# A change to a kernel

A Trainium2 kernel in Tile. Each change is traced through the code before it is run; then its result is given, and at the end why.

## The inputs

From the reference program:

~~~python
D_MODEL = 1024
BATCH = 1
SEQ = 256
DEPTH = 2
CHUNK = 64
EPS = 1e-6
CONV_CH = D_MODEL // 2
CONV_WIDTH = 31
GLA_HEADS = 4
GLA_DK = D_MODEL // 16
GLA_DV = D_MODEL // 8
GLA_GATE_RANK = 16
GLA_GATE_TAU = 16.0
FOX_HEADS = 16
FOX_HD = D_MODEL // FOX_HEADS
Q_BLOCK = 128
PEER_HEADS = 8
PEER_NKEYS = 128
PEER_N = PEER_NKEYS * PEER_NKEYS
PEER_QDIM = 256
PEER_TOPK = 16
PEER_TOKEN_BLOCK = 128
EVEN_IN = 2 * CONV_CH + 2 * GLA_HEADS * GLA_DK + 2 * GLA_HEADS * GLA_DV + GLA_GATE_RANK
ODD_IN = 3 * FOX_HEADS * FOX_HD + FOX_HEADS
DEPTH_2 = 1
N_Q_HEADS = 8
N_KV_HEADS = 2
HEAD_DIM = 64
Q_GROUP = N_Q_HEADS // N_KV_HEADS
ATT_WIDTH = N_Q_HEADS * HEAD_DIM
KV_WIDTH = N_KV_HEADS * HEAD_DIM
WINDOW = 128
ATT_BLOCK = 128
SGU_WIDTH = D_MODEL // 2
SGU_GROUPS = 8
SGU_GROUP_DIM = SGU_WIDTH // SGU_GROUPS
SGU_CHUNK = 128
N_BRANCHES = 2
IN_WIDTH = ATT_WIDTH + 2 * KV_WIDTH + 2 * SGU_WIDTH + N_BRANCHES * D_MODEL
D_FF = 256 * ((8 * D_MODEL // 3 + 255) // 256)
def setup_inputs(seed=0):
    out = dict(first_inputs(seed))
    for name, value in second_inputs(seed + 1).items():
        if name != "x":
            out[name + "_2"] = value
    return out
def setup_inputs(seed=0):
    import zlib
    import numpy as np
    out = dict(_drawn_inputs(seed))
    spreads = {}
    factors = {'ev_conv_ln_b': 4.533,
     'ev_gate_b': 2.918,
     'od_q_norm_g': 4.445,
     'od_k_norm_g': 4.658,
     'ffn_norm': 3.79,
     'q_norm_2': 8.0,
     'k_norm_2': 8.0,
     'sinks_2': 115.264,
     'sgu_norm_2': 5.371,
     'conv_b_2': 4.786,
     'b_s_2': 3.157,
     'ffn_norm_2': 2.836}
    for name, (base, spread) in spreads.items():
        noise = np.random.default_rng([zlib.crc32(name.encode()), seed]).standard_normal(out[name].shape)
        drawn = base * np.exp(spread * noise) if base else spread * noise
        out[name] = jnp.asarray(drawn.astype(out[name].dtype))
    for name, factor in factors.items():
        out[name] = (out[name] * factor).astype(out[name].dtype)
    return out
~~~

## The kernel

This version passes the check below. Parts that the changes do not touch are left out, as marked.

~~~python
from collections import deque
from contextlib import ExitStack
import numpy as np
import concourse.bass as bass
import concourse.tile as tile
from concourse import mybir
from concourse._compat import with_exitstack
F32 = mybir.dt.float32
F32R = mybir.dt.float32r
BF16 = mybir.dt.bfloat16
I32 = mybir.dt.int32
U32 = mybir.dt.uint32
AF = mybir.ActivationFunctionType
OP = mybir.AluOpType
AX = mybir.AxisListType
PSUM = bass.MemoryType.PSUM
P = 128
S = 256
D = 1024
KD = 8
EPS = 1e-6
NEG = -1e30
# ... lines 23 to 26 left out
NCH = 128
# ... lines 28 to 33 left out
def _cols(v):
    return np.asarray(v).reshape(-1, P).T
def _blk_t(w):
    c = w.shape[1] // P
    return w.reshape(KD, P, c, P).transpose(2, 1, 0, 3).reshape(c, P, KD * P)
def _layout_cols():
    names = [("ev_norm", 8), ("od_norm", 8), ("ffn0", 8), ("ffn1", 8), ("mix2", 8), ("ffn2", 8),
             ("convw", 4 * CONVW), ("convb", 4), ("lng", 4), ("lnb", 4), ("glag", 1),
             ("odq", 1), ("odk", 1), ("q2", 1), ("k2", 1), ("sinks", 8),
             ("cw2", 3 * NUP), ("cb2", NUP), ("fgb", 16)]
    off, at = {}, 0
# ... lines 45 to 49 left out
def _head_perm():
    order = []
    for i in range(4):
        for h in (i, i + 4):
            order.extend(range(h * 64, (h + 1) * 64))
    return np.array(order)
def _constants():
    i = np.arange(P)
    ident = np.eye(P, dtype=np.float32)
    ones = np.ones((P, P), np.float32)
    bd64 = (i[:, None] // 64 == i[None, :] // 64).astype(np.float32)
    upper = (i[:, None] <= i[None, :]).astype(np.float32)
    tri64 = upper * bd64 / 16.0
    iota = np.broadcast_to(i.astype(np.float32), (P, P))
    causal = np.where(i[:, None] >= i[None, :], 0.0, NEG).astype(np.float32)
    lm = []
    for half in LEVELS:
        blk = i // (2 * half)
        second = (i // half) % 2
        lm.append(((blk[:, None] == blk[None, :]) & (second[:, None] == 0) & (second[None, :] == 1)))
    lm.append(i[:, None] == i[None, :])
    lmask = np.stack(lm, 1).astype(np.float32).reshape(P, 7 * P)
    qi = i[:, None]
    kj = np.arange(2 * P)[None, :]
    dist = qi + P - kj
# ... lines 75 to 88 stand in the diff
    for a in range(16):
        for b in range(16):
            if (a + 1) * (b + 1) <= 16:
                out.append((a, b))
    return out
assert len(_pairs()) == NCAND
def host_layout(v):
    v = {k: np.asarray(x) for k, x in v.items()}
    o = dict(_constants())
    o["xT"] = v["x"][0].reshape(S, KD, P).transpose(2, 1, 0)
    def rep(a, n):
        return np.broadcast_to(np.asarray(a).reshape(1, -1), (P, n))
    two = lambda a: np.concatenate([a, a]).reshape(P, 1)
    parts = {
        "ev_norm": _cols(v["ev_norm_mix"][0]), "od_norm": _cols(v["od_norm_mix"][0]),
        "ffn0": _cols(v["ffn_norm"][0]), "ffn1": _cols(v["ffn_norm"][1]),
        "mix2": _cols(v["mix_norm_2"][0]), "ffn2": _cols(v["ffn_norm_2"][0]),
        "convw": v["ev_conv_w"][0].reshape(CONVW, 4, P).transpose(2, 1, 0).reshape(P, 4 * CONVW),
        "convb": _cols(v["ev_conv_b"][0]), "lng": _cols(v["ev_conv_ln_g"][0]),
        "lnb": _cols(v["ev_conv_ln_b"][0]), "glag": _cols(v["ev_gla_norm_g"][0]),
        "odq": two(v["od_q_norm_g"][0]), "odk": two(v["od_k_norm_g"][0]),
        "q2": two(v["q_norm_2"][0]), "k2": two(v["k_norm_2"][0]),
        "sinks": rep(v["sinks_2"][0], 8),
        "cw2": v["conv_w_2"][0].reshape(3, NUP, P).transpose(2, 1, 0).reshape(P, 3 * NUP),
        "cb2": _cols(v["conv_b_2"][0]), "fgb": rep(v["od_fgate_b"][0], 16),
    }
    o["colp"] = np.concatenate([parts[n] for n in COLS], 1)
    o["gw2"] = np.concatenate([v["ev_gate_w2"][0], v["ev_gate_b"]], 0)
    o["sgug"] = rep(v["sgu_norm_2"][0], 512)
    o["wsT"] = v["w_s_2"][0].transpose(2, 0, 1).reshape(P, 8 * P)
    o["bs"] = v["b_s_2"][0].reshape(1, 8 * P)
    w = v["ev_w_in"][0]
    o["glrw"] = w[:, 2560:2576].reshape(KD, P, 16).transpose(1, 0, 2).reshape(P, KD * 16)
    nat = lambda m: m.reshape(4, 2, P, 512).transpose(0, 2, 1, 3).reshape(4, P, D)
    aval, agate = _blk_t(w[:, 0:512]), _blk_t(w[:, 512:1024])
    inter = np.stack([aval, agate], 1).reshape(8, P, D)
    o["s_even"] = np.concatenate([
        inter, _blk_t(w[:, 1280:1536]), _blk_t(w[:, 1024:1280]), nat(w[:, 1536:2048]),
        _blk_t(w[:, 2048:2560]), _blk_t(v["ev_w_out"][0])])
    w = v["od_w_in"][0]
    o["fzw"] = w[:, 3072:3088].reshape(KD, P, 16).transpose(1, 0, 2).reshape(P, KD * 16)
    o["s_odd"] = np.concatenate([
        w[:, 2048:3072].reshape(KD, P, D), _blk_t(w[:, 0:1024]), _blk_t(w[:, 1024:2048]),
        _blk_t(v["od_w_out"][0])])
    for l in range(2):
        o[f"s_wq{l}"] = _blk_t(v["peer_wq"][l])
        o[f"keys{l}"] = v["peer_keys"][l].reshape(16, P, P).transpose(2, 0, 1).reshape(P, 16 * P)
        o[f"s_u{l}"] = v["peer_u"][l].reshape(P, P, KD, P).transpose(1, 3, 2, 0).reshape(NCH, P, D)
        o[f"s_v{l}"] = v["peer_v"][l].reshape(P, P, D).transpose(1, 0, 2)
    w = v["w_in_2"][0]
    hp = _head_perm()
# ... lines 140 to 147 stand in the diff
    o["s_down"] = (v["w_down_2"][0].reshape(NFF, P, KD, P).transpose(2, 0, 1, 3)
                   .reshape(NFF, 8, P, P).transpose(0, 2, 1, 3).reshape(NFF, P, D))
    return {k: np.ascontiguousarray(x) for k, x in o.items()}
STREAM = [("s_even", 28), ("s_wq0", 16), ("s_u0", NCH), ("s_v0", NCH), ("s_odd", 32), ("s_wq1", 16),
          ("s_u1", NCH), ("s_v1", NCH), ("s_mix2", 46), ("s_up", NUP), ("s_down", NFF)]
class Background:
    def __init__(self):
        self.q = deque()
        self.credit = 0.0
    def add(self, gen):
        self.q.append(gen)
    def _one(self):
        try:
            return next(self.q[0])
        except StopIteration:
            self.q.popleft()
            return 0.0
    def run(self, ns):
        if not self.q:
# ... lines 167 to 169 left out
        while self.q and self.credit > 0:
            self.credit -= self._one()
    def drain(self):
        while self.q:
            self._one()
        self.credit = 0.0
class Flow:
    def __init__(self):
        self.active = []
    def add(self, gen):
        self.active.append(gen)
    def step(self):
        self.active = [g for g in self.active if next(g, self) is not self]
    def drain(self):
        while self.active:
            self.step()
class Stream:
    def __init__(self, nc, pool, aps, raw, parts, look):
        self.nc, self.pool, self.aps = nc, pool, aps
        self.raw_n, self.parts_n, self.look = raw, parts, look
        self.raws, self.split = deque(), deque()
        self.i_dma = self.i_split = self.i_use = 0
        self.n = len(aps)
    def _dma(self):
        t = self.pool.tile([P, D], F32, tag="w_raw", name="w_raw", bufs=self.raw_n)
        self.nc.sync.dma_start(t, self.aps[self.i_dma])
        self.raws.append(t)
        self.i_dma += 1
    def _split(self):
        nc = self.nc
        while self.i_dma < min(self.n, self.i_split + self.raw_n):
            self._dma()
        raw = self.raws.popleft()
        hi = self.pool.tile([P, D], F32R, tag="w_hi", name="w_hi", bufs=self.parts_n)
        lo = self.pool.tile([P, D], F32R, tag="w_lo", name="w_lo", bufs=self.parts_n)
        nc.scalar.activation(hi, raw, AF.Copy)
        nc.vector.tensor_sub(lo, raw, hi.bitcast(F32))
        self.split.append((hi, lo))
        self.i_split += 1
    def prime(self):
        while self.i_split < min(self.n, self.i_use + self.look):
            self._split()
    def get(self, held=0):
        self.i_use += 1
        while self.i_split < min(self.n, self.i_use + min(self.look, self.parts_n - 1 - held)):
# ... lines 215 to 217 left out
def body(ctx: ExitStack, tc: tile.TileContext, a, out, phases=(0, 6)):
    nc = tc.nc
    ctx.enter_context(tc.manual_schedule())
    base = ctx.enter_context(tc.tile_pool(name="base", bufs=1))
    ring = ctx.enter_context(tc.tile_pool(name="ring", bufs=1))
    psum = ctx.enter_context(tc.tile_pool(name="psum", bufs=1, space=PSUM))
    def pj(name="pj"):
        return psum.tile([P, 512], F32, tag="pj", name=name, bufs=2)
    def pa(name="pa"):
        return psum.tile([P, 512], F32, tag="pa", name=name, bufs=2)
    def acc(i, name="acc"):
        return psum.tile([P, 512], F32, tag=f"acc{i}", name=f"{name}{i}")
# ... lines 230 to 232 left out
    epst = base.tile([P, 1], F32, name="epst")
# ... lines 234 to 239 left out
    ident, ones, bd64, upper, tri64, iota, causal = [cb[:, i * P:(i + 1) * P] for i in range(7)]
    def col(name, i=0, n=1):
        at, w = COLS[name]
        assert i + n <= w
        return cols[:, at + i:at + i + n]
# ... lines 245 to 250 left out
    flow = Flow()
    def mm(o, l, r, start, stop):
        nc.tensor.matmul(o, l, r, start=start, stop=stop, skip_group_check=True)
    def mm3(o, l, r, start, stop):
        mm(o, l[0], r[0], start, False)
        mm(o, l[0], r[1], False, False)
        mm(o, l[1], r[0], False, stop)
    def split_to(hi, lo, src):
        nc.scalar.activation(hi, src, AF.Copy)
        nc.vector.tensor_sub(lo, src, hi.bitcast(F32))
# ... lines 261 to 263 left out
    def preload(func):
        nc.scalar.activation(scr, epst, func)
    def bcast_rows(o, src):
        nc.tensor.transpose(o, src.to_broadcast([P, P]), ident)
    def norm_h(pool, gain, room=None):
        h = new_h(pool)
        if room is None:
            room = pool.tile([P, KD, S], F32, name="n_room")
        ps = pa("n_ps")
        for k in range(KD):
            nc.scalar.activation(room[:, k], xT[:, k], AF.Square)
            for tb in range(2):
                mm(ps[:, tb:tb + 1], room[:, k, tb * P:(tb + 1) * P], ones[:, 0:1], k + tb == 0, k == KD - 1)
        rs = base.tile([P, 2], F32, name="n_rs", tag="n_rs")
        nc.scalar.activation(rs, ps[:, 0:2], AF.Sqrt, bias=epst, scale=1.0 / D)
        nc.vector.reciprocal(rs, rs)
        rb = pa("n_rb")
        for tb in range(2):
            bcast_rows(rb[:, tb * P:(tb + 1) * P], rs[:, tb:tb + 1])
        if st.i_use == 0:
            st.prime()
        for k in range(KD + 1):
            if k < KD:
                nc.vector.scalar_tensor_tensor(room[:, k], xT[:, k], col(gain, k), rb[:, :S],
                                               op0=OP.mult, op1=OP.mult)
                nc.scalar.activation(h[0][:, k], room[:, k], AF.Copy)
            if k > 0:
                nc.vector.tensor_sub(h[1][:, k - 1], room[:, k - 1], h[0][:, k - 1].bitcast(F32))
        return h
    def proj_t(h, o, ks=tuple(range(KD)), w=None, w_off=0, first=True, last=True):
        if w is None:
            w = st.get()
        for k in ks:
            wk = [t[:, w_off + k * P:w_off + (k + 1) * P] for t in w]
            mm3(o, wk, [t[:, k] for t in h], first and k == ks[0], last and k == ks[-1])
    def out_proj(y, n0=0):
        for n in range(n0, KD):
            ps = pj("wo")
            proj_t(y, ps[:, :S])
            residual(n, ps[:, :S])
            if n == KD - 3:
                preload(AF.Sqrt)
# ... lines 306 to 309 left out
    def residual(n, ps):
        nc.vector.tensor_add(xT[:, n], xT[:, n], ps)
    def even():
        with ExitStack() as es:
            sp = es.enter_context(tc.tile_pool(name="ev", bufs=1))
            tp = es.enter_context(tc.tile_pool(name="ev_t", bufs=2))
# ... lines 316 to 322 left out
            f2 = lambda t: t.rearrange("p a b -> p (a b)")
# ... lines 324 to 331 left out
            vn = sp.tile([P, 2, 512], F32, name="vn")
# ... lines 333 to 339 left out
            def decays():
# ... lines 341 to 355 left out
                zab = tp.tile([P, 512], F32, name="zab", tag="t512")
# ... lines 357 to 408 left out
            flow.drain()
            def levels():
# ... lines 411 to 425 left out
                for half, z in zip(LEVELS, zs):
                    nb = 512 // (2 * half)
                    bb = f2(bT).rearrange("p (b t) -> p b t", t=2 * half)
# ... lines 429 to 455 left out
            flow.drain()
            def states():
                for c in range(3):
                    tb, r = divmod(c, 2)
                    ps = pa("s_ps")
                    for p in range(2):
                        for e in range(2):
                            hd = 2 * p + e
# ... lines 464 to 477 left out
            def inner(hd, tb):
                p, e = divmod(hd, 2)
                pr = slice(e * 64, (e + 1) * 64)
# ... lines 481 to 499 left out
            def head_norm(p):
                ps = pa("o_ps")
                sq = tp.tile([P, 512], F32, name="osq", tag="t512")
# ... lines 503 to 506 left out
                rs = tp.tile([P, 4], F32, name="ors", tag="ors")
# ... lines 508 to 510 left out
                rb = pa("rb")
# ... lines 512 to 522 left out
            def layer_norm():
# ... lines 524 to 535 left out
                sq = sp.tile([P, 4, S], F32, name="csq")
# ... lines 537 to 547 left out
                rb = pa("rs_b")
# ... lines 549 to 559 left out
            for hd in range(4):
# ... lines 561 to 565 left out
                if hd == 2:
                    bg.drain()
# ... lines 568 to 580 left out
            po = [pj("wo") for _ in range(2)]
# ... lines 582 to 584 left out
            flow.drain()
# ... lines 586 to 589 left out
    def peer(l):
        with ExitStack() as es:
            sp = es.enter_context(tc.tile_pool(name=f"pe{l}", bufs=1))
            tp = es.enter_context(tc.tile_pool(name=f"pe_t{l}", bufs=2))
            X = sp.tile([P, NCH, S], F32, name="X")
# ... lines 595 to 624 left out
            def topk(b, tb):
                e, hd = b % 2, b // 2
# ... lines 627 to 697 left out
            def gates():
# ... lines 699 to 718 left out
                def put(t0, g):
                    gt = g.rearrange("p (t c) -> p c t", t=GT)
                    c = done["c"]
                    if c > 0:
                        nc.vector.tensor_mul(X[:, 0:c, t0:t0 + GT], gt[:, 0:c], X[:, 0:c, t0:t0 + GT])
                    if c < NCH:
                        nc.vector.tensor_copy(X[:, c:NCH, t0:t0 + GT], gt[:, c:NCH])
# ... lines 726 to 728 left out
                for s in range(n + 2):
# ... lines 730 to 735 left out
                    yield G_COST
            def score(b):
                ps = pa("sc_ps")
                for tb in range(2):
                    mm(ps[:, tb * P:(tb + 1) * P], qT[:, b, tb * P:(tb + 1) * P], keys[:, b * P:(b + 1) * P],
                       tb == 0, tb == 1)
                nc.scalar.activation(sc[:, b].rearrange("p t n -> p (t n)"), ps[:, :S], AF.Copy)
                for tb in range(2):
                    bg.add(topk(b, tb))
            for b in range(16):
                ps = pj("pq")
                proj_t(h, ps[:, :S])
                nc.scalar.activation(qT[:, b], ps[:, :S], AF.Copy)
# ... lines 749 to 752 left out
            bg.add(route())
            bg.add(gates())
            for c in range(NCH):
                if c >= first_temp:
                    while len(bg.q) > 1:
                        bg._one()
                ps = pj("pu")
                proj_t(h, ps[:, :S])
                td = done["t"]
                if td < S:
                    nc.scalar.activation(X[:, c, td:], ps[:, td:S], AF.Gelu)
                if td > 0:
                    gl = tp.tile([P, S], F32, name="gl", tag="gl")
                    nc.scalar.activation(gl[:, :td], ps[:, :td], AF.Gelu)
                    nc.vector.tensor_mul(X[:, c, :td], X[:, c, :td], gl[:, :td])
                done["c"] = c + 1
                bg.run(U_SLACK)
            bg.drain()
            wq = deque()
            def wsplit(c):
                j = c % KD
                wh, wl = h[0][:, j:j + 2], h[1][:, j:j + 2]
                split_to(wh.rearrange("p a b -> p (a b)"), wl.rearrange("p a b -> p (a b)"),
                         X[:, c:c + 2].rearrange("p a b -> p (a b)"))
                wq.append((wh, wl))
            va = [acc(i, "pv") for i in range(4)]
            wsplit(0)
            for c in range(NCH):
                if c % 2 == 0:
                    if c + 2 < NCH:
                        wsplit(c + 2)
                    wcur = wq.popleft()
                vb = st.get()
                for db in range(KD):
                    mm3(va[db // 2][:, (db % 2) * S:(db % 2 + 1) * S], [t[:, db * P:(db + 1) * P] for t in vb],
                        [t[:, c % 2] for t in wcur], c == 0 and db % 2 == 0, c == NCH - 1)
# ... lines 789 to 906 stand in the diff
            wsT = sp.tile([P, 8, P], F32, name="wsT")
# ... lines 908 to 924 stand in the diff
                    mm3(ps[:, tb * P:(tb + 1) * P], [t[:, k, tb * P:(tb + 1) * P] for t in h],
# ... lines 926 to 932 stand in the diff
                    k = 2 * j + kk
# ... lines 934 to 1025 stand in the diff
                for j in range(4):
                    w = st.get()
                    for r in range(2):
                        n = 2 * j + r
                        ps = pj("o_ps")
                        proj_t(y, ps[:, :S], (0, 1, 2, 3), w=w, w_off=r * 512)
                        if nm == "a":
                            nc.vector.tensor_mul(gt[:, n], gt[:, n], ps[:, :S])
                        else:
# ... lines 1035 to 1044 stand in the diff
            tp = es.enter_context(tc.tile_pool(name="ml_t", bufs=2))
            h = norm_h(sp, "ffn2")
            m = (sp.tile([P, NFF, S], F32R, name="m_hi"), sp.tile([P, NFF, S], F32R, name="m_lo"))
            def conv(ps, b):
                z = tp.tile([P, S], F32, name="z", tag="z", bufs=4)
                w = lambda j: col("cw2", 3 * b + j)
                nc.scalar.activation(z, ps[:, :S], AF.Identity, scale=w(2), bias=col("cb2", b))
                for j in (1, 0):
                    s = 2 - j
                    nc.vector.scalar_tensor_tensor(z[:, s:], ps[:, :S - s], w(j), z[:, s:], op0=OP.mult, op1=OP.add)
                return z
            for i in range(NFF):
                zz = []
                for e in range(2):
                    ps = pj("up")
                    proj_t(h, ps[:, :S])
                    zz.append(conv(ps, i + e * NFF))
                sg = tp.tile([P, S], F32, name="sg", tag="sg")
                nc.scalar.activation(sg, zz[0], AF.Silu)
                nc.vector.tensor_mul(sg, sg, zz[1])
                split_to(m[0][:, i], m[1][:, i], sg)
            w = None
            for n in range(KD):
                ps = pj("dn")
                for i in range(NFF):
# ... lines 1070 to 1072 left out
                    mm3(ps[:, :S], [t[:, (f % 8) * P:(f % 8 + 1) * P] for t in w], [t[:, i] for t in m],
                        i == 0, i == NFF - 1)
                residual(n, ps[:, :S])
                nc.sync.dma_start(out[:, n], xT[:, n])
    steps = [even, lambda: peer(0), odd, lambda: peer(1), mix2, mlp]
# ... lines 1078 to 1081 left out
def kernel(**inputs):
    import concourse.bacc as bacc
    from concourse.bass_utils import run_bass_kernel_spmd
    arrays = host_layout(inputs)
    nc = bacc.Bacc("TRN2", target_bir_lowering=False, num_devices=1)
    aps = {k: nc.dram_tensor(f"in_{k}", x.shape, F32, kind="ExternalInput").ap() for k, x in arrays.items()}
# ... lines 1088 to 1090 left out
    r = run_bass_kernel_spmd(nc, [{f"in_{k}": x for k, x in arrays.items()}], core_ids=[0])
    y = r.results[0]["out_xT"]
    return np.ascontiguousarray(y.transpose(2, 1, 0).reshape(1, S, D))
~~~

## The check

Each version is built for the chip and then run in the instruction-level simulator with its race detector on. The run must end, and the outputs must be finite and agree with the reference within bounds. A version can fail by a data race, a semaphore race, a deadlock, NaN or inf, wrong values, a read of memory that it has not written, or a refusal by the build. The simulator fills memory that was never written with NaN and refuses most reads of bytes that still belong to an earlier tile. Tile gives a tile its slot at its first write; tiles of one tag take their slots in the order in which the code first writes them, while other ready work may be reordered; a deadlock over slots is found when the kernel is built.

## Change 1, to the kernel above

~~~diff
--- before.py
+++ after.py
@@ -75,14 +75,14 @@
     valid = (dist >= 0) & (dist < P)
     slopes = np.exp2(-8.0 * (np.arange(8, dtype=np.float32) + 1.0) / 8)
     alibi = np.where(valid[:, None, :], -slopes[None, :, None] * dist[:, None, :].astype(np.float32), NEG)
-    sel = np.zeros((P, 16, P), np.float32)
+    sel = np.zeros((48, 16, P), np.float32)
     for h in range(16):
-        sel[h, h, :] = 1.0
+        sel[h, h, :] = sel[32 + h, h, :] = 1.0
     return {
         "c_base": np.concatenate([ident, ones, bd64, upper, tri64, iota, causal], 1).astype(np.float32),
         "c_lmask": lmask,
         "c_alibi": alibi.astype(np.float32).reshape(P, 8 * 2 * P),
-        "c_sel": sel[:16].reshape(16, 16 * P),
+        "c_sel": sel.reshape(48, 16 * P),
     }
 def _pairs():
     out = []
@@ -140,8 +140,8 @@
     half = lambda m: m.reshape(4, P, 4, 2, P).transpose(2, 1, 3, 0, 4).reshape(4, P, D)
     ga, gb = _blk_t(w[:, 1792:2816]), _blk_t(w[:, 2816:3840])
     o["s_mix2"] = np.concatenate([
-        _blk_t(w[:, 512:640]), _blk_t(w[:, 640:768]), nat(w[:, 1280:1792]), _blk_t(w[:, 0:512][:, hp]),
-        _blk_t(w[:, 768:1280]), ga, gb,
+        _blk_t(w[:, 512:640]), _blk_t(w[:, 640:768]), nat(w[:, 1280:1792]), _blk_t(w[:, 768:1280]),
+        _blk_t(w[:, 0:512][:, hp]), ga, gb,
         half(v["w_oa_2"][0][hp]), half(v["w_ob_2"][0]), _blk_t(v["w_out_2"][0])])
     up = _blk_t(v["w_up_2"][0])
     o["s_up"] = np.stack([up[:NFF], up[NFF:]], 1).reshape(NUP, P, D)
@@ -789,118 +789,205 @@
             for i in range(4):
                 nc.vector.tensor_add(xT[:, 2 * i:2 * i + 2].rearrange("p a b -> p (a b)"),
                                      xT[:, 2 * i:2 * i + 2].rearrange("p a b -> p (a b)"), va[i])
+    def rms_heads(qk, sq, items, gains, tp):
+        n = len(items)
+        ps = pa("qn_ps")
+        ind = bd64[:, 0:P:64]
+        for i, b in enumerate(items):
+            for tb in range(2):
+                j = 4 * i + 2 * tb
+                mm(ps[:, j:j + 2], sq[:, b, tb * P:(tb + 1) * P], ind, i + tb == 0, True)
+        rs = tp.tile([P, 4 * n], F32, name="qn_rs", tag="qn_rs")
+        nc.scalar.activation(rs, ps[:, :4 * n], AF.Sqrt, bias=epst, scale=1.0 / 64)
+        nc.vector.reciprocal(rs, rs)
+        rx = tp.tile([P, 4 * n, 64], F32, name="qn_rx", tag="qn_rx")
+        nc.scalar.activation(rx, rs.unsqueeze(2).to_broadcast([P, 4 * n, 64]), AF.Copy)
+        yield
+        for i0 in range(0, n, 2):
+            m = min(2, n - i0)
+            rb = pa("qn_rb")
+            for i in range(i0, i0 + m):
+                for tb in range(2):
+                    j = 4 * i + 2 * tb
+                    nc.tensor.transpose(rb[:, ((i - i0) * 2 + tb) * P:((i - i0) * 2 + tb + 1) * P],
+                                        rx[:, j:j + 2].rearrange("p a b -> p (a b)"), ident)
+            for i in range(i0, i0 + m):
+                b = items[i]
+                nc.vector.scalar_tensor_tensor(qk[:, b], qk[:, b], gains[i], rb[:, (i - i0) * S:(i - i0 + 1) * S],
+                                               op0=OP.mult, op1=OP.mult)
+            yield
+    def head_chain(tp, q, k, bias, shift, sink, v, po, last):
+        lg = acc(head_chain.n % 2, "lg")
+        head_chain.n += 1
+        lt = [lg[:, 0:P], lg[:, P:P + S]]
+        for tb in range(2):
+            n = (tb + 1) * P
+            mm(lt[tb], q[:, tb * P:n], k[:, 0:n], tb == 0, False)
+            bias(lt[tb], tb)
+        yield
+        mx = tp.tile([P, 6], F32, name="mx", tag="mx", bufs=6)
+        pb = tp.tile([P, 3, P], F32, name="pb", tag="pb", bufs=4)
+        pbt = [pb[:, 0], pb[:, 1:3].rearrange("p a b -> p (a b)")]
+        for tb in range(2):
+            m = mx[:, tb:tb + 1]
+            if sink is None:
+                nc.vector.tensor_reduce(m, lt[tb], axis=AX.X, op=OP.max, negate=True)
+                nc.vector.tensor_scalar(m, m, shift[tb], shift[tb], op0=OP.subtract, op1=OP.add)
+            else:
+                nc.vector.tensor_reduce(m, lt[tb], axis=AX.X, op=OP.max)
+                nc.vector.tensor_scalar(m, m, sink, -1.0, op0=OP.max, op1=OP.mult)
+        for tb in range(2):
+            nc.scalar.activation(pbt[tb], lt[tb], AF.Exp, bias=mx[:, tb:tb + 1], accum_out=mx[:, 2 + tb:3 + tb])
+        if sink is not None:
+            nc.scalar.activation(mx[:, 4:6], mx[:, 0:2], AF.Exp, bias=sink)
+        yield
+        if sink is not None:
+            nc.vector.tensor_add(mx[:, 2:4], mx[:, 2:4], mx[:, 4:6])
+        nc.vector.reciprocal(mx[:, 2:4], mx[:, 2:4])
+        for tb in range(2):
+            nc.vector.tensor_scalar(pbt[tb], pbt[tb], mx[:, 2 + tb:3 + tb], None, op0=OP.mult)
+        yield
+        pt = pa("pt")
+        for j in range(3):
+            nc.tensor.transpose(pt[:, j * P:(j + 1) * P], pb[:, j], ident)
+        yield
+        pts = tp.tile([P, 3, P], F32, name="pts", tag="pts", bufs=3)
+        nc.scalar.activation(pts.rearrange("p a b -> p (a b)"), pt[:, :3 * P], AF.Copy)
+        yield
+        o = po()
+        mm(o[:, 0:P], v[:, 0], pts[:, 0], True, True)
+        mm(o[:, P:S], v[:, 0], pts[:, 1], False, False)
+        mm(o[:, P:S], v[:, 1], pts[:, 2], False, True)
+        yield
+        if last is not None:
+            last()
+    head_chain.n = 0
+    def bf16_masks(sp):
+        identb = sp.tile([P, P], BF16, name="identb")
+        causalb = sp.tile([P, P], BF16, name="causalb")
+        nc.vector.tensor_copy(identb, ident)
+        nc.vector.tensor_copy(causalb, causal)
+        return identb, causalb
+    def pair_chains(b, heads, tp, qk, kb, y, bias, shift, sink, vcol, vn):
+        box = {}
+        out = []
+        for e, hd in enumerate(heads):
+            pr = slice(e * 64, (e + 1) * 64)
+            def po(e=e, pr=pr):
+                if e == 0:
+                    box["po"] = acc(2 + b % 2, "po")
+                return box["po"][pr]
+            def last():
+                split_to(y[0][:, b], y[1][:, b], box["po"][:, :S])
+            out.append(head_chain(tp, qk[pr, b], qk[pr, kb], bias(hd), shift(hd), sink(hd),
+                                  vn[:, :, vcol(hd):vcol(hd) + 64], po, last if e else None))
+        return out
     def odd():
         with ExitStack() as es:
             sp = es.enter_context(tc.tile_pool(name="od", bufs=1))
             tp = es.enter_context(tc.tile_pool(name="od_t", bufs=2))
-            h = norm_h(sp, "od_norm")
             fw = sp.tile([P, KD * 16], F32, name="fzw")
             nc.gpsimd.dma_start(fw, a["fzw"])
-            sel = sp.tile([16, 16, P], F32, name="sel")
-            nc.gpsimd.dma_start(sel, a["c_sel"].rearrange("p (h t) -> p h t", h=16))
-            fws = (sp.tile([P, KD * 16], F32R, name="fws_h"), sp.tile([P, KD * 16], F32R, name="fws_l"))
-            split_to(fws[0], fws[1], fw)
-            ps = pa("fz_ps")
-            for tb in range(2):
-                for k in range(KD):
-                    mm3(ps[:, tb * 16:(tb + 1) * 16], [t[:, k, tb * P:(tb + 1) * P] for t in h],
-                        [t[:, k * 16:(k + 1) * 16] for t in fws], tb == 0 and k == 0, k == KD - 1)
-            z = sp.tile([P, 2, 16], F32, name="fz")
-            for tb in range(2):
-                nc.vector.tensor_add(z[:, tb], ps[:, tb * 16:(tb + 1) * 16], col("fgb", 0, 16))
-            zab = sp.tile([P, 2, 16], F32, name="fzab")
-            nc.scalar.activation(zab, z, AF.Abs)
-            nc.scalar.activation(zab, zab, AF.Exp, scale=-1.0)
-            nc.scalar.activation(zab, zab, AF.Ln, bias=1.0)
-            lf = sp.tile([P, 2, 16], F32, name="lf")
+            self32 = sp.tile([48, 16, P], F32, name="sel32")
+            nc.gpsimd.dma_start(self32, a["c_sel"].rearrange("p (h t) -> p h t", h=16))
+            h = norm_h(sp, "od_norm")
             f2 = lambda t: t.rearrange("p a b -> p (a b)")
-            nc.vector.scalar_tensor_tensor(f2(lf), f2(z), 0.0, f2(zab), op0=OP.min, op1=OP.subtract)
+            identb, causalb = bf16_masks(sp)
+            cq = sp.tile([P, 2, 16], F32, name="cq")
+            nck = sp.tile([48, S], F32R, name="nck")
+            sel = sp.tile([48, 16, P], F32R, name="sel")
+            vn = sp.tile([P, 2, D], F32, name="vn")
+            gq = sp.tile([P, 1], F32, name="gq")
+            nc.vector.tensor_scalar(gq, col("odq"), 0.125, None, op0=OP.mult)
+            def forget():
+                fws = (sp.tile([P, KD * 16], F32R, name="fws_h"), sp.tile([P, KD * 16], F32R, name="fws_l"))
+                split_to(fws[0], fws[1], fw)
+                yield
+                ps = pa("fz_ps")
+                for tb in range(2):
+                    for k in range(KD):
+                        mm3(ps[:, tb * 16:(tb + 1) * 16], [t[:, k, tb * P:(tb + 1) * P] for t in h],
+                            [t[:, k * 16:(k + 1) * 16] for t in fws], tb == 0 and k == 0, k == KD - 1)
+                yield
+                z = sp.tile([P, 2, 16], F32, name="fz")
+                for tb in range(2):
+                    nc.vector.tensor_add(z[:, tb], ps[:, tb * 16:(tb + 1) * 16], col("fgb", 0, 16))
+                zab = sp.tile([P, 2, 16], F32, name="fzab")
+                nc.scalar.activation(zab, z, AF.Abs)
+                nc.scalar.activation(zab, zab, AF.Exp, scale=-1.0)
+                nc.scalar.activation(zab, zab, AF.Ln, bias=1.0)
+                preload(AF.Sqrt)
+                lf = sp.tile([P, 2, 16], F32, name="lf")
+                nc.vector.scalar_tensor_tensor(f2(lf), f2(z), 0.0, f2(zab), op0=OP.min, op1=OP.subtract)
+                nc.scalar.activation(f2(sel), f2(self32), AF.Copy)
+                nc.scalar.activation(nck, self32[:, 0:2].rearrange("p a b -> p (a b)"), AF.Copy, scale=0.0)
+                yield
+                ps = pa("c_ps")
+                mm(ps[:, 0:16], upper, lf[:, 0], True, True)
+                mm(ps[:, 16:32], ones, lf[:, 0], False, False)
+                mm(ps[:, 16:32], upper, lf[:, 1], False, True)
+                mm(ps[0:16, 64:64 + P], lf[:, 0], upper, False, True)
+                mm(ps[0:16, 64 + P:64 + S], lf[:, 0], ones, False, False)
+                mm(ps[0:16, 64 + P:64 + S], lf[:, 1], upper, False, True)
+                yield
+                nc.vector.tensor_copy(f2(cq), ps[:, 0:32])
+                ck = sp.tile([16, S], F32, name="ck")
+                nc.vector.tensor_scalar(ck, ps[0:16, 64:64 + S], -1.0, None, op0=OP.mult)
+                nc.scalar.activation(nck[0:16], ck, AF.Copy)
+                yield
+                nc.vector.tensor_sub(nck[32:48], ck, nck[0:16].bitcast(F32))
+                yield
+            flow.add(forget())
             va = [acc(i, "va") for i in range(4)]
-            vn = sp.tile([P, 2, D], F32, name="vn")
             for k in range(KD):
                 w = st.get()
                 for tb in range(2):
                     hk = [t[:, k, tb * P:(tb + 1) * P] for t in h]
                     for n in range(2):
                         mm3(va[tb * 2 + n], hk, [t[:, n * 512:(n + 1) * 512] for t in w], k == 0, k == KD - 1)
+                flow.step()
             for tb in range(2):
                 for n in range(2):
                     nc.scalar.activation(vn[:, tb, n * 512:(n + 1) * 512], va[tb * 2 + n], AF.Copy)
-            ps = pa("c_ps")
-            mm(ps[:, 0:16], upper, lf[:, 0], True, True)
-            mm(ps[:, 16:32], ones, lf[:, 0], False, False)
-            mm(ps[:, 16:32], upper, lf[:, 1], False, True)
-            mm(ps[0:16, 64:64 + P], lf[:, 0], upper, False, True)
-            mm(ps[0:16, 64 + P:64 + S], lf[:, 0], ones, False, False)
-            mm(ps[0:16, 64 + P:64 + S], lf[:, 1], upper, False, True)
-            cq = sp.tile([P, 2, 16], F32, name="cq")
-            nc.vector.tensor_copy(f2(cq), ps[:, 0:32])
-            nck = sp.tile([16, S], F32, name="nck")
-            nc.vector.tensor_scalar(nck, ps[0:16, 64:64 + S], -1.0, None, op0=OP.mult)
+            flow.drain()
             qk = sp.tile([P, 16, S], F32, name="qk")
             sq = sp.tile([P, 16, S], F32, name="qk_sq")
-            for b in range(16):
-                ps = pj("qk_ps")
-                proj_t(h, ps[:, :S])
-                nc.vector.tensor_copy(qk[:, b], ps[:, :S])
-                nc.scalar.activation(sq[:, b], qk[:, b], AF.Square)
-            for b in range(0, 16, 2):
-                ps = pa("qn_ps")
-                mm(ps, bd64, sq[:, b:b + 2].rearrange("p a b -> p (a b)"), True, True)
-                nc.scalar.activation(sq[:, b:b + 2].rearrange("p a b -> p (a b)"), ps, AF.Sqrt,
-                                     bias=epst, scale=1.0 / 64)
-            nc.vector.reciprocal(sq, sq)
-            for b in range(16):
-                nc.vector.scalar_tensor_tensor(qk[:, b], qk[:, b], col("odq" if b < 8 else "odk"), sq[:, b],
-                                               op0=OP.mult, op1=OP.mult)
-            nc.vector.tensor_scalar(qk[:, 0:8], qk[:, 0:8], 0.125, None, op0=OP.mult)
             y = (sp.tile([P, KD, S], F32R, name="y_hi"), sp.tile([P, KD, S], F32R, name="y_lo"))
+            def bias(hd):
+                def add(lt, tb):
+                    n = (tb + 1) * P
+                    mm(lt, sel[:, hd], nck[:, 0:n], False, False)
+                    mm(lt[:, tb * P:n], identb, causalb, False, True)
+                return add
+            pending = deque()
+            def quad(b):
+                yield from rms_heads(qk, sq, [b, 8 + b, b + 1, 9 + b], [gq, col("odk"), gq, col("odk")], tp)
+                preload(AF.Exp)
+                for bb in (b, b + 1):
+                    pending.extend(pair_chains(bb, (2 * bb, 2 * bb + 1), tp, qk, 8 + bb, y, bias,
+                                               lambda hd: [cq[:, tb, hd:hd + 1] for tb in range(2)],
+                                               lambda hd: None, lambda hd: hd * 64, vn))
+            def advance():
+                if pending:
+                    flow.add(pending.popleft())
+                flow.step()
             for b in range(8):
-                po = acc(2 + b % 2, "po")
-                for e in range(2):
-                    hd = 2 * b + e
-                    pr = slice(e * 64, (e + 1) * 64)
-                    lg = acc(e, "lg")
-                    lt = [lg[:, 0:P], lg[:, P:P + S]]
-                    for tb in range(2):
-                        n = (tb + 1) * P
-                        mm(lt[tb], qk[pr, b, tb * P:(tb + 1) * P], qk[pr, 8 + b, 0:n], tb == 0, False)
-                        mm(lt[tb], sel[:, hd], nck[:, 0:n], False, False)
-                        mm(lt[tb][:, tb * P:n], ident, causal, False, True)
-                    mx = tp.tile([P, 4], F32, name="mx", tag="mx", bufs=4)
-                    pb = tp.tile([P, 3, P], F32, name="pb", tag="pb", bufs=3)
-                    for tb in range(2):
-                        n = (tb + 1) * P
-                        pbt = pb[:, 0] if tb == 0 else pb[:, 1:3].rearrange("p a b -> p (a b)")
-                        nc.vector.tensor_reduce(mx[:, tb:tb + 1], lt[tb], axis=AX.X, op=OP.max, negate=True)
-                        nc.vector.tensor_scalar(mx[:, tb:tb + 1], mx[:, tb:tb + 1], cq[:, tb, hd:hd + 1],
-                                                cq[:, tb, hd:hd + 1], op0=OP.subtract, op1=OP.add)
-                        nc.scalar.activation(pbt, lt[tb], AF.Exp, bias=mx[:, tb:tb + 1],
-                                             accum_out=mx[:, 2 + tb:3 + tb])
-                    nc.vector.reciprocal(mx[:, 2:4], mx[:, 2:4])
-                    for tb in range(2):
-                        pbt = pb[:, 0] if tb == 0 else pb[:, 1:3].rearrange("p a b -> p (a b)")
-                        nc.vector.tensor_scalar(pbt, pbt, mx[:, 2 + tb:3 + tb], None, op0=OP.mult)
-                    pt = pa("pt")
-                    for j in range(3):
-                        nc.tensor.transpose(pt[:, j * P:(j + 1) * P], pb[:, j], ident)
-                    pts = tp.tile([P, 3, P], F32, name="pts", tag="pts", bufs=3)
-                    nc.vector.tensor_copy(pts.rearrange("p a b -> p (a b)"), pt[:, :3 * P])
-                    hv = slice(hd * 64, (hd + 1) * 64)
-                    mm(po[pr, 0:P], vn[:, 0, hv], pts[:, 0], True, True)
-                    mm(po[pr, P:S], vn[:, 0, hv], pts[:, 1], False, False)
-                    mm(po[pr, P:S], vn[:, 1, hv], pts[:, 2], False, True)
-                split_to(y[0][:, b], y[1][:, b], po[:, :S])
-            for n in range(KD):
-                ps = pj("wo")
-                proj_t(y, ps[:, :S])
-                residual(n, ps[:, :S])
+                for bb in (b, 8 + b):
+                    ps = pj("qk_ps")
+                    proj_t(h, ps[:, :S])
+                    nc.vector.tensor_copy(qk[:, bb], ps[:, :S])
+                    nc.scalar.activation(sq[:, bb], ps[:, :S], AF.Square)
+                    advance()
+                if b % 2:
+                    flow.add(quad(b - 1))
+            while pending or flow.active:
+                advance()
+            out_proj(y)
     def mix2():
         with ExitStack() as es:
             sp = es.enter_context(tc.tile_pool(name="m2", bufs=1))
             tp = es.enter_context(tc.tile_pool(name="m2_t", bufs=2))
-            h = norm_h(sp, "mix2")
-            alibi = sp.tile([P, 8, S], F32, name="alibi")
+            alibi = sp.tile([P, 8, S], BF16, name="alibi")
             nc.gpsimd.dma_start(alibi, a["c_alibi"].rearrange("p (h t) -> p h t", h=8))
             sgug = sp.tile([P, 512], F32, name="sgug")
             nc.gpsimd.dma_start(sgug, a["sgug"])
@@ -908,17 +995,25 @@
             nc.gpsimd.dma_start(wsT, a["wsT"].rearrange("p (g t) -> p g t", g=8))
             bs = sp.tile([1, 8, P], F32, name="bs")
             nc.gpsimd.dma_start(bs, a["bs"].rearrange("p (g t) -> p g t", g=8))
-            for g in range(8):
-                nc.vector.tensor_mul(wsT[:, g], wsT[:, g], upper)
+            h = norm_h(sp, "mix2")
+            identb, _ = bf16_masks(sp)
+            gq = sp.tile([P, 1], F32, name="gq")
+            nc.vector.tensor_scalar(gq, col("q2"), 0.125, None, op0=OP.mult)
             f2 = lambda t: t.rearrange("p a b -> p (a b)")
             qk = sp.tile([P, 5, S], F32, name="qk")
             sq = sp.tile([P, 5, S], F32, name="qk_sq")
+            vn = sp.tile([P, 2, P], F32, name="vn")
+            sv = sp.tile([P, 2, 512], F32, name="sv")
+            su = sp.tile([P, 4, S], F32, name="su")
+            ya = (sp.tile([P, 4, S], F32R, name="ya_hi"), sp.tile([P, 4, S], F32R, name="ya_lo"))
+            yg = (sp.tile([P, 4, S], F32R, name="yg_hi"), sp.tile([P, 4, S], F32R, name="yg_lo"))
+            def qk_out(b, ps):
+                nc.vector.tensor_copy(qk[:, b], ps[:, :S])
+                nc.scalar.activation(sq[:, b], ps[:, :S], AF.Square)
             ps = pj("k_ps")
             proj_t(h, ps[:, :S])
-            nc.vector.tensor_copy(qk[:, 4], ps[:, :S])
-            nc.scalar.activation(sq[:, 4], qk[:, 4], AF.Square)
+            qk_out(4, ps)
             w = st.get()
-            vn = sp.tile([P, 2, P], F32, name="vn")
             ps = pj("v_ps")
             for tb in range(2):
                 for k in range(KD):
@@ -926,7 +1021,6 @@
                         [t[:, k * P:(k + 1) * P] for t in w], tb == 0 and k == 0, k == KD - 1)
             nc.scalar.activation(f2(vn), ps[:, :S], AF.Copy)
             va = [acc(0, "va"), acc(1, "va")]
-            sv = sp.tile([P, 2, 512], F32, name="sv")
             for j in range(4):
                 w = st.get()
                 for kk in range(2):
@@ -934,92 +1028,69 @@
                     for tb in range(2):
                         hk = [t[:, k, tb * P:(tb + 1) * P] for t in h]
                         mm3(va[tb], hk, [t[:, kk * 512:(kk + 1) * 512] for t in w], k == 0, k == KD - 1)
-            for b in range(4):
-                ps = pj("q_ps")
-                proj_t(h, ps[:, :S])
-                nc.vector.tensor_copy(qk[:, b], ps[:, :S])
-                nc.scalar.activation(sq[:, b], qk[:, b], AF.Square)
+                nc.vector.tensor_mul(wsT[:, 2 * j:2 * j + 2], wsT[:, 2 * j:2 * j + 2],
+                                     upper.unsqueeze(1).to_broadcast([P, 2, P]))
             for tb in range(2):
                 nc.scalar.activation(sv[:, tb], va[tb], AF.Gelu_apprx_tanh)
-            su = sp.tile([P, 4, S], F32, name="su")
             for b in range(4):
                 ps = pj("su_ps")
                 proj_t(h, ps[:, :S])
                 nc.scalar.activation(su[:, b], ps[:, :S], AF.Gelu_apprx_tanh)
-            ssq = sp.tile([P, 2], F32, name="ssq")
-            for tb in range(2):
-                t = tp.tile([P, 512], F32, name="svsq", tag="t512")
-                nc.scalar.activation(t, sv[:, tb], AF.Square, accum_out=ssq[:, tb:tb + 1])
-            nc.scalar.activation(ssq, ssq, AF.Sqrt, bias=epst, scale=1.0 / 512)
-            for b0, n in ((0, 2), (2, 2), (4, 1)):
-                ps = pa("qn_ps")
-                mm(ps[:, :n * S], bd64, f2(sq[:, b0:b0 + n]), True, True)
-                nc.scalar.activation(f2(sq[:, b0:b0 + n]), ps[:, :n * S], AF.Sqrt, bias=epst, scale=1.0 / 64)
-            nc.vector.reciprocal(sq, sq)
-            for b in range(5):
-                nc.vector.scalar_tensor_tensor(qk[:, b], qk[:, b], col("q2" if b < 4 else "k2"), sq[:, b],
-                                               op0=OP.mult, op1=OP.mult)
-            nc.vector.tensor_scalar(qk[:, 0:4], qk[:, 0:4], 0.125, None, op0=OP.mult)
-            nc.vector.reciprocal(ssq, ssq)
-            for tb in range(2):
-                nc.vector.scalar_tensor_tensor(sv[:, tb], sv[:, tb], ssq[:, tb:tb + 1], sgug,
-                                               op0=OP.mult, op1=OP.mult)
-            ya = (sp.tile([P, 4, S], F32R, name="ya_hi"), sp.tile([P, 4, S], F32R, name="ya_lo"))
-            yg = (sp.tile([P, 4, S], F32R, name="yg_hi"), sp.tile([P, 4, S], F32R, name="yg_lo"))
-            ys = sp.tile([P, 4, S], F32, name="ys")
-            for p in range(4):
-                ps = pa("mx_ps")
-                for e in range(2):
-                    g = 2 * p + e
-                    o = ps[e * 64:(e + 1) * 64]
-                    for tb in range(2):
-                        mm(o[:, tb * P:(tb + 1) * P], sv[:, tb, g * 64:(g + 1) * 64], wsT[:, g], tb == 0, False)
-                        mm(o[:, tb * P:(tb + 1) * P], ones[0:1, 0:64], bs[:, g], False, True)
-                nc.vector.tensor_mul(ys[:, p], ps[:, :S], su[:, p])
-                split_to(yg[0][:, p], yg[1][:, p], ys[:, p])
-            def attend(b):
-                po = acc(2 + b % 2, "po")
-                for e in range(2):
-                    hd = b + 4 * e
-                    pr = slice(e * 64, (e + 1) * 64)
-                    lg = acc(e, "lg")
-                    lt = [lg[:, 0:P], lg[:, P:P + S]]
-                    for tb in range(2):
-                        n = (tb + 1) * P
-                        mm(lt[tb], qk[pr, b, tb * P:(tb + 1) * P], qk[pr, 4, 0:n], tb == 0, False)
-                        mm(lt[tb], ident, alibi[:, hd, S - n:S], False, True)
-                    mx = tp.tile([P, 6], F32, name="mx", tag="mx", bufs=4)
-                    pb = tp.tile([P, 3, P], F32, name="pb", tag="pb", bufs=3)
-                    for tb in range(2):
-                        pbt = pb[:, 0] if tb == 0 else pb[:, 1:3].rearrange("p a b -> p (a b)")
-                        nc.vector.tensor_reduce(mx[:, tb:tb + 1], lt[tb], axis=AX.X, op=OP.max)
-                        nc.vector.tensor_scalar(mx[:, tb:tb + 1], mx[:, tb:tb + 1], col("sinks", hd), -1.0,
-                                                op0=OP.max, op1=OP.mult)
-                        nc.scalar.activation(pbt, lt[tb], AF.Exp, bias=mx[:, tb:tb + 1],
-                                             accum_out=mx[:, 2 + tb:3 + tb])
-                        nc.scalar.activation(mx[:, 4 + tb:5 + tb], mx[:, tb:tb + 1], AF.Exp, bias=col("sinks", hd))
-                    nc.vector.tensor_add(mx[:, 2:4], mx[:, 2:4], mx[:, 4:6])
-                    nc.vector.reciprocal(mx[:, 2:4], mx[:, 2:4])
-                    for tb in range(2):
-                        pbt = pb[:, 0] if tb == 0 else pb[:, 1:3].rearrange("p a b -> p (a b)")
-                        nc.vector.tensor_scalar(pbt, pbt, mx[:, 2 + tb:3 + tb], None, op0=OP.mult)
-                    pt = pa("pt")
-                    for j in range(3):
-                        nc.tensor.transpose(pt[:, j * P:(j + 1) * P], pb[:, j], ident)
-                    pts = tp.tile([P, 3, P], F32, name="pts", tag="pts", bufs=3)
-                    nc.vector.tensor_copy(pts.rearrange("p a b -> p (a b)"), pt[:, :3 * P])
-                    hv = slice(e * 64, (e + 1) * 64)
-                    mm(po[pr, 0:P], vn[:, 0, hv], pts[:, 0], True, True)
-                    mm(po[pr, P:S], vn[:, 0, hv], pts[:, 1], False, False)
-                    mm(po[pr, P:S], vn[:, 1, hv], pts[:, 2], False, True)
-                split_to(ya[0][:, b], ya[1][:, b], po[:, :S])
+            preload(AF.Sqrt)
+            def spatial():
+                ssq = sp.tile([P, 2], F32, name="ssq")
+                for tb in range(2):
+                    t = tp.tile([P, 512], F32, name="svsq", tag="t512")
+                    nc.scalar.activation(t, sv[:, tb], AF.Square, accum_out=ssq[:, tb:tb + 1])
+                nc.scalar.activation(ssq, ssq, AF.Sqrt, bias=epst, scale=1.0 / 512)
+                nc.vector.reciprocal(ssq, ssq)
+                yield
+                for tb in range(2):
+                    nc.vector.scalar_tensor_tensor(sv[:, tb], sv[:, tb], ssq[:, tb:tb + 1], sgug,
+                                                   op0=OP.mult, op1=OP.mult)
+                    yield
+                for p in range(4):
+                    ps = pa("mx_ps")
+                    for e in range(2):
+                        g = 2 * p + e
+                        o = ps[e * 64:(e + 1) * 64]
+                        for tb in range(2):
+                            mm(o[:, tb * P:(tb + 1) * P], sv[:, tb, g * 64:(g + 1) * 64], wsT[:, g], tb == 0, False)
+                            mm(o[:, tb * P:(tb + 1) * P], ones[0:1, 0:64], bs[:, g], False, True)
+                    nc.vector.tensor_mul(su[:, p], ps[:, :S], su[:, p])
+                    nc.scalar.activation(yg[0][:, p], su[:, p], AF.Copy)
+                    yield
+                    nc.vector.tensor_sub(yg[1][:, p], su[:, p], yg[0][:, p].bitcast(F32))
+                    yield
+            for b in range(4):
+                ps = pj("q_ps")
+                proj_t(h, ps[:, :S])
+                qk_out(b, ps)
+            def bias(hd):
+                def add(lt, tb):
+                    mm(lt, identb, alibi[:, hd, S - (tb + 1) * P:S], False, True)
+                return add
+            pending = deque()
+            def queue():
+                yield from rms_heads(qk, sq, [4, 0, 1, 2, 3], [col("k2"), gq, gq, gq, gq], tp)
+                preload(AF.Exp)
+                for b in range(4):
+                    pending.extend(pair_chains(b, (b, b + 4), tp, qk, 4, ya, bias, lambda hd: None,
+                                               lambda hd: col("sinks", hd), lambda hd: (hd // 4) * 64, vn))
+            def advance():
+                if pending:
+                    flow.add(pending.popleft())
+                flow.step()
+            flow.add(spatial())
+            flow.add(queue())
             gt = sp.tile([P, 16, S], F32, name="gt")
             for b in range(16):
                 ps = pj("g_ps")
                 proj_t(h, ps[:, :S])
                 nc.vector.tensor_copy(gt[:, b], ps[:, :S])
-                if b % 4 == 3:
-                    attend(b // 4)
+                advance()
+            while pending or flow.active:
+                advance()
             for i in range(4):
                 nc.scalar.activation(f2(gt[:, 4 * i:4 * i + 4]), f2(gt[:, 4 * i:4 * i + 4]), AF.Sigmoid)
             for nm, y in (("a", ya), ("b", yg)):
@@ -1035,10 +1106,7 @@
                             nc.vector.tensor_mul(gt[:, 8 + n], gt[:, 8 + n], ps[:, :S])
                             nc.vector.tensor_add(gt[:, n], gt[:, n], gt[:, 8 + n])
                             split_to(h[0][:, n], h[1][:, n], gt[:, n])
-            for n in range(KD):
-                ps = pj("wo")
-                proj_t(h, ps[:, :S])
-                residual(n, ps[:, :S])
+            out_proj(h)
     def mlp():
         with ExitStack() as es:
             sp = es.enter_context(tc.tile_pool(name="ml", bufs=1))
~~~

### Trace

1. The hunks, in order.
 - `_constants`: `sel` becomes 48 rows, with ones at rows `h` and `32 + h`; `c_sel` becomes (48, 2048).
 - `host_layout`: in `s_mix2` the blocks of columns 768:1280 move ahead of the q blocks.
 - New helpers: `rms_heads` (tags `pa`, `qn_rs`, `qn_rx`), `head_chain` (tags `acc0`..`acc3`, `pa`, `mx` 6, `pb` 4, `pts` 3), `bf16_masks` and `pair_chains`.
 - `odd`: DMAs move ahead of the norm, the forget gate becomes generator `forget`, `nck` and `sel` become F32R on 48 partitions, q and k projections alternate, and attention runs through `flow`.
 - `mix2`: `alibi` becomes BF16, su comes before q, `spatial` and `queue` are generators, and `ys` is gone.
 - Both phases end in `out_proj`.

2. `c_sel`. The old return took `sel[:16]` and the new one reshapes 48x16x128 to (48, 2048). The load is `self32 = sp.tile([48, 16, P])` from `a["c_sel"]` with `h=16`, so the shapes match. Rows 16 to 31 are zero on both sides. Closed.

3. `nck`. `nc.scalar.activation(nck, self32[:, 0:2]..., AF.Copy, scale=0.0)` writes all 48 rows by 256 columns with zeros from finite input. Rows 0:16 then take the rounded `ck`, and `nck[32:48]` takes `ck - nck[0:16]`. Both SBUF inputs start at partition 0, so they share a quadrant, as the Trainium skill's VectorE page asks. The product with `sel[:, hd]` gives hi[hd] + lo[hd], and no unwritten row is read. Closed.

4. `forget` against the V loop. V uses `acc0`..`acc3` and `forget` uses `pa`. `c_ps` is started by `mm(ps[:, 0:16], upper, lf[:, 0], True, True)`, which clears the bank on all four quadrants, and the later pieces use start=False on disjoint columns. That agrees with the Trainium skill's PSUM page. `flow.drain()` stands before the first reader of `cq` or `nck`. Closed.

5. `rms_heads`. `ind = bd64[:, 0:P:64]` is [128, 2]. For item 0, tb 0 writes columns 0:2 and tb 1 writes 2:4; for item 3, tb 1 writes 14:16. Only the first has start=True. `rx` widens each statistic to 64 columns, and the transpose of `rx[:, j:j+2]` puts head e on rows 64e to 64e+63. `rb` fills at most 4 x 128 = 512 columns, one bank. `gq` carries the 0.125. In mix2, n = 5 needs 20 columns and the last trip has m = 1. The arithmetic is right.

6. Slots. A chain entering at step t writes `lg` at t and reads it at t+1. Chain t+2 takes the same bank afterwards.
 - `pb` lives from stage 2 to stage 4, three chains, against 4 buffers.
 - `pts` lives across one step against 3.
 - `pt` lives from stage 4 to stage 5, and at most one `qn_rb`, `qn_ps` or `mx_ps` comes between, against 2 `pa` buffers.
 - `po` of pair b is first written at relative step 2b+5 and split at 2b+7. Pair b+2 writes that bank at 2b+9.
 No slot waits on a later instruction, so no deadlock is visible.

7. `lg` accumulation. For tb 0, start=True clears the bank; tb 1 writes columns 128:384 with start=False onto clear bits. The `po` halves start separately on partitions 0:64 and 64:128, which are different quadrants. Different row tiles (q on 64:128, then `sel` on rows 0:48) write one bank in turn. The PSUM warning on row tiles applies to this pattern. The removed lines had the same sequence with 16 rows instead of 48, so the change adds no new kind of overlap, although that does not prove the pattern safe on silicon.

8. Dtypes. `alibi` is filled from an F32 source by `nc.gpsimd.dma_start`, and the Trainium skill's DMA page allows a casting DMA from GpSimd only, which this is. The values are a power of two times an integer up to 127, exact in bf16; -1e30 only has to stay very negative. `causalb` and `identb` are written by `bf16_masks` before use. Closed.

9. Stream order in mix2. The layout is now k, v, nat (4), su (4), q (4), ga and gb (16), half (8), out (8): 46 entries. The code takes k, v, 4 for `va`, 4 for `su_ps`, 4 for `q_ps`, 16 for `g_ps`, 8, then 8. The order matches.

10. Does stream order in `odd` match as well? The layout, which no hunk touches, is
 `w[:, 2048:3072].reshape(KD, P, D), _blk_t(w[:, 0:1024]), _blk_t(w[:, 1024:2048]), _blk_t(v["od_w_out"][0])`.
 That is V at 0..7, q0..q7 at 8..15, k0..k7 at 16..23 and out at 24..31. `_blk_t` transposes the column block to the front, so blocks are in ascending order. The removed loop `for b in range(16)` took q0..q7 into `qk[:, 0..7]` and k0..k7 into `qk[:, 8..15]`, using gain `"odq" if b < 8`. So the stream hands entries out in layout order.

11. The new loop is `for b in range(8): for bb in (b, 8 + b):` with `proj_t(h, ps[:, :S])`, where `w is None` leads to `st.get()`. First trip: b=0, bb=0 takes entry 8 (q0) into `qk[:, 0]`; bb=8 takes entry 9 (q1) into `qk[:, 8]`, which should hold k0. Second trip: b=1, bb=1 takes q2, and bb=9 takes q3. Middle: b=4, bb=4 takes entry 16 (k0), and bb=12 takes k1. Last: b=7, bb=7 takes entry 22 (k6), and bb=15 takes k7. Only `qk[:, 0]` and `qk[:, 15]` hold their own block.

12. Could anything undo this? `quad` reads items `[b, 8 + b, b + 1, 9 + b]` with gains q, k, q, k, and `pair_chains` uses `qk[pr, b]` against `qk[pr, 8 + bb]`, so the readers assume correct placement. Stream construction lies in left-out lines, but the diff does not alter them, and the removed loop fixes their order. The count of gets is still 8 + 16 + 8 = 32, so later phases stay aligned and nothing hangs.

13. Size of the error. Every head pair uses at least one wrong q or k projection. The q and k gains are scaled by 4.445 and 4.658, so logits are far from flat and the softmax picks other tokens. V and out projection are right, so the branch is finite but different, and it is added to `xT` by `residual`. RMS scaling and max subtraction keep everything finite.

14. Weighing. Slots, unwritten rows, dtypes and the mix2 order close. The one certain fault is the q/k order in `odd`, present on every schedule and silent until the comparison. The forecast is finite wrong values.

Verdict before the run: it gives wrong values (chance of passing: 3 in 100).

### Result

The version failed with a data race.

~~~text
PsumBankConflict: PSUM bank conflict (core 0): PE WRITE(lg1_12732) and the earlier PE WRITE(lg1_12732) both use PSUM bank 7, partitions 0-31, and nothing orders them: the earlier instruction is PE instruction #8165 and engine PE is only synchronized with PE instructions through #8128. PSUM collision: two Tensor Engine matmuls from different row tiles (stationary operands at SBUF partitions 64 and 0, tiling mode 64x128) write the same PSUM bank quadrant (partitions 0-127 and 0-127) without ordering. The PE array runs different row tiles of one tiling mode concurrently; on trn2 this is NRT error 1004 (PSUM_COLLISION) at 4 or more fp32 columns per matmul and silently wrong sums at 1-2 columns.
Prior Instruction I-12733 :  PE Matmult out=[dt.float32@lg1_12732_set:[[512, 128], [1, 128]]] in=[dt.float32@qk_12333_set+264192:[[4096, 64], [1, 128]], dt.float32@qk_12333_set+262144:[[4096, 64], [1, 128]]] start_tensor_calc=True stop_tensor_calc=False tile_size=(64, 128) tile_position=(64, 0) 
Current Instruction I-12734 :  PE Matmult out=[dt.float32@lg1_12732_set:[[512, 128], [1, 128]]] in=[dt.float32r@nck_12099_set:[[256, 48], [1, 128]], dt.float32r@sel_12100_set+128:[[2048, 48], [1, 128]]] start_tensor_calc=False stop_tensor_calc=False tile_size=(64, 128) tile_position=(0, 0) 
~~~

## Trying a fix

PE instruction I-12733 is the score product of an `e == 1` head: `qk[pr, b]` sits on partitions 64 to 127, so its tile is (64, 128) at (64, 0). I-12734 adds `mm(lt, sel[:, hd], nck[:, 0:n], False, False)` to the same `lg1` bank from 48 rows at partition 0. That is tile (64, 128) at (0, 0): another row tile of the same mode. Sixteen rows had not filled a 64-row tile; the widening to 48 set it off, which step 7 passed over. Both operands need a full-height tile, the shape the mask product already uses. Zero rows up to 128 supply it and keep hi and lo rows in place. Steps 10 to 12 also hold: the loop takes q and k alternately, so `s_odd` must interleave them. Changing the layout keeps the new loop.

~~~diff
--- before.py
+++ after.py
@@ -76,5 +76,5 @@
     slopes = np.exp2(-8.0 * (np.arange(8, dtype=np.float32) + 1.0) / 8)
     alibi = np.where(valid[:, None, :], -slopes[None, :, None] * dist[:, None, :].astype(np.float32), NEG)
-    sel = np.zeros((48, 16, P), np.float32)
+    sel = np.zeros((P, 16, P), np.float32)
     for h in range(16):
         sel[h, h, :] = sel[32 + h, h, :] = 1.0
@@ -83,5 +83,5 @@
         "c_lmask": lmask,
         "c_alibi": alibi.astype(np.float32).reshape(P, 8 * 2 * P),
-        "c_sel": sel.reshape(48, 16 * P),
+        "c_sel": sel.reshape(P, 16 * P),
     }
 def _pairs():
@@ -129,5 +129,6 @@
     o["fzw"] = w[:, 3072:3088].reshape(KD, P, 16).transpose(1, 0, 2).reshape(P, KD * 16)
     o["s_odd"] = np.concatenate([
-        w[:, 2048:3072].reshape(KD, P, D), _blk_t(w[:, 0:1024]), _blk_t(w[:, 1024:2048]),
+        w[:, 2048:3072].reshape(KD, P, D),
+        np.stack([_blk_t(w[:, 0:1024]), _blk_t(w[:, 1024:2048])], 1).reshape(16, P, D),
         _blk_t(v["od_w_out"][0])])
     for l in range(2):
@@ -889,5 +890,5 @@
             fw = sp.tile([P, KD * 16], F32, name="fzw")
             nc.gpsimd.dma_start(fw, a["fzw"])
-            self32 = sp.tile([48, 16, P], F32, name="sel32")
+            self32 = sp.tile([P, 16, P], F32, name="sel32")
             nc.gpsimd.dma_start(self32, a["c_sel"].rearrange("p (h t) -> p h t", h=16))
             h = norm_h(sp, "od_norm")
@@ -895,6 +896,6 @@
             identb, causalb = bf16_masks(sp)
             cq = sp.tile([P, 2, 16], F32, name="cq")
-            nck = sp.tile([48, S], F32R, name="nck")
-            sel = sp.tile([48, 16, P], F32R, name="sel")
+            nck = sp.tile([P, S], F32R, name="nck")
+            sel = sp.tile([P, 16, P], F32R, name="sel")
             vn = sp.tile([P, 2, D], F32, name="vn")
             gq = sp.tile([P, 1], F32, name="gq")
~~~

The bias product now spans all 128 rows, so no two row tiles of one mode meet in `lg1`; `mix2` already follows a 64-row product with a 128-row one. All rows of `self32`, `sel` and `nck` are written, and the extra ones contribute zero. The bytes per partition stay the same. Stacking gives q0, k0, q1, k1, still 32 entries. The remaining risk is a later slot, rounding or ordering fault that the stopped run hid. Chance of passing: 85 in 100.

The patched version passed the check.

The run confirms that the patched version passes, though not on a chip. The full-height bias product cures the collision; the price is a larger `c_sel` load and zero rows. The interleaved `s_odd` was not tested alone, so the run does not prove it separately. Taking q and k in the old order in the loop, with the old layout, would also match.

## Why change 1 failed

The rule that decides the case stands in the message and in the Trainium skill's PSUM page: different row tiles of one tiling mode may not write one bank quadrant unordered. Before the change `sel` had 16 rows, likely a 32-row tile and so another mode than the 64-row product; the old tile size is not printed. A chip would be harmed: the page measures error 1004 at four or more fp32 columns, and these matmuls have 128 or 256.

The order of `s_odd` rests on a second rule: `st.get()` hands entries out in layout order, so the layout and the loop have to agree. The end of `get` and the construction of the stream are left out, so this order is inferred from `_dma`, which takes `self.aps[self.i_dma]` in turn, and from the removed loop.

The trace in hindsight. Step 7 went wrong. It named the pair and the row-tile warning, then closed with "The removed lines had the same sequence with 16 rows instead of 48, so the change adds no new kind of overlap". It assumed that the row count has no effect on the tiling mode. `nck = sp.tile([48, S], F32R, name="nck")` beside the 64-row `qk[pr, b]` showed it: with array tiles of 32 or 64 rows, 16 fits the first and 48 needs the second, the mode of the product before it.

Steps 10 to 12 hold on a recount. That second fault is absent from the patched version, whose `np.stack([_blk_t(w[:, 0:1024]), _blk_t(w[:, 1024:2048])], 1)` interleaves the blocks. Its wrong values are likely, but no run had it alone. Step 14 called it the one certain fault and missed the earlier stop.

To carry over. When a change alters the row count of a matmul operand, round it up to its tile height and compare mode and start row with the neighbouring matmuls into the same PSUM bank and quadrant. The same mode at different start rows is a collision unless something beyond the engine's queue order orders the two writes: 16 rows growing to 48 can join the mode of a 64-row matmul at partition 64.
